# A change to a kernel

A Trainium2 kernel in raw Bass. Each change is traced through the code before it is run; then its result is given, and at the end why.

## The inputs

From the reference program:

~~~python
D_MODEL = 1024
BATCH = 1
SEQ = 512
DEPTH = 4
CTX_LEN = 256
GRID_W = 64
N_MIXERS = 3
EPS = 1e-6
GDN_HEAD_DIM = 128
GDN_QK_HEADS = D_MODEL // GDN_HEAD_DIM
GDN_V_HEADS = 2 * GDN_QK_HEADS
GDN_KEY_DIM = GDN_QK_HEADS * GDN_HEAD_DIM
GDN_VAL_DIM = GDN_V_HEADS * GDN_HEAD_DIM
GDN_CONV_DIM = 2 * GDN_KEY_DIM + GDN_VAL_DIM
GDN_IN_DIM = GDN_CONV_DIM + GDN_VAL_DIM + 4 * GDN_V_HEADS
GDN_CONV_WIDTH = 4
GDN_CHUNK = 64
LRU_WIDTH = D_MODEL
LRU_BLOCKS = 8
LRU_BLOCK = LRU_WIDTH // LRU_BLOCKS
LRU_CONV_WIDTH = 4
LRU_C = 8.0
ATT_HEAD_DIM = 64
ATT_Q_HEADS = D_MODEL // ATT_HEAD_DIM
ATT_KV_HEADS = ATT_Q_HEADS // 4
ATT_GROUP = ATT_Q_HEADS // ATT_KV_HEADS
ATT_Q_DIM = ATT_Q_HEADS * ATT_HEAD_DIM
ATT_KV_DIM = ATT_KV_HEADS * ATT_HEAD_DIM
ATT_IN_DIM = 2 * ATT_Q_DIM + 2 * ATT_KV_DIM
ATT_WINDOW = 128
ATT_BLOCK = 128
ROPE_BASE = 10000.0
N_GDN_LAYERS = (DEPTH + 2) // 3
N_LRU_LAYERS = (DEPTH + 1) // 3
N_ATT_LAYERS = DEPTH // 3
~~~

The reference program's inputs, by name, type and shape:

~~~text
x: float32 [1, 512, 1024]
c: float32 [1, 1024]
ctx: float32 [1, 256, 1024]
c_ctx: float32 [1024]
ada_w: float32 [4, 1024, 3072]
ada_b: float32 [4, 3072]
norm_pre: float32 [4, 1024]
norm_post: float32 [4, 1024]
gdn_w_in: float32 [2, 1024, 6208]
gdn_conv_w: float32 [2, 4, 4096]
gdn_a_log: float32 [2, 2, 16]
gdn_dt_bias: float32 [2, 2, 16]
gdn_g_norm: float32 [2, 128]
gdn_w_out: float32 [2, 2048, 1024]
lru_w_in: float32 [1, 1024, 2048]
lru_conv_w: float32 [1, 4, 1024]
lru_conv_b: float32 [1, 1024]
lru_w_ra: float32 [1, 2, 8, 128, 128]
lru_b_ra: float32 [1, 2, 1024]
lru_w_ri: float32 [1, 2, 8, 128, 128]
lru_b_ri: float32 [1, 2, 1024]
lru_lam: float32 [1, 2, 1024]
lru_w_out: float32 [1, 1024, 1024]
att_w_in: float32 [1, 1024, 2560]
att_sinks: float32 [1, 16]
att_w_out: float32 [1, 1024, 1024]
~~~

## The kernel

This version passes the check below. Parts that the changes do not touch are left out, as marked.

~~~python
from contextlib import ExitStack
import numpy as np
import concourse.bass as bass
from concourse import mybir
F32 = mybir.dt.float32
U32 = mybir.dt.uint32
BF16 = mybir.dt.bfloat16
ACT = mybir.ActivationFunctionType
ALU = mybir.AluOpType
AX = mybir.AxisListType
ds = bass.ds
D = 1024
# ... lines 13 to 16 left out
NT = T // P
# ... lines 18 to 20 left out
PARTS = ((0, CTX), (CTX, T))
GH = 8
# ... lines 23 to 25 left out
AKV, AGRP, AHD, WIN = 4, 4, 64, 128
# ... lines 27 to 67 left out
        self.sem, self.base = entry
        self.per, self.step, self.n = per, step, 0
        entry[1] += loops * per * step
    def at(self, h, k=None):
        k = self.per if k is None else k
        return h * (self.per * self.step) + (self.base + k * self.step)
# ... lines 74 to 83 left out
def build(nc, a):
    ctx = ExitStack()
    with ctx:
# ... lines 87 to 106 left out
        env.ps = ctx.enter_context(nc.psum_tensor("ps", [P, 8, 512], F32))
# ... lines 108 to 117 left out
        for l in range(LAYERS_RUN):
# ... lines 119 to 121 left out
            elif l % 3 == 1:
# ... lines 123 to 152 left out
def carve(env, specs):
    o, out = 0, {}
    for name, shape, *count in specs:
        n = int(np.prod(shape))
        views = []
        for _ in range(count[0] if count else 1):
# ... lines 159 to 161 left out
            elif len(shape) == 3:
# ... lines 163 to 172 left out
def start_phase(env):
# ... lines 174 to 218 left out
    def scalar(act):
# ... lines 220 to 223 left out
        act.copy(env.stat[:, 0, 0:16], c).then_inc(act_s.sem, 1)
# ... lines 225 to 236 left out
def ada_phase(env):
# ... lines 238 to 272 left out
    def scalar(act):
        with act.Fori(0, DEPTH) as h:
            for c in range(NCH):
                act.wait_ge(used.sem, used.at(h, c + 1))
                act.wait_ge(summed.sem, summed.at(h, c + 1 - 2))
                act.copy(v.part[:, c % 2], env.ps[:, c % 2, :]).then_inc(kept.sem, 1)
# ... lines 279 to 305 left out
def norm_phase(env, l):
# ... lines 307 to 340 left out
    def tensor(pe):
        pe.wait_ge(dv.sem, dv.at(0))
        for k in range(KD):
            for s, (t0, t1) in enumerate(((0, CT), (CT, NT))):
                if k >= 2:
                    pe.wait_ge((ev_c, ev_l)[s].sem, (ev_c, ev_l)[s].at(0, k - 1))
                for t in range(t0, t1):
# ... lines 348 to 351 left out
def project(pe, env, slot, banks):
    for b, (t0, t1) in zip(banks, PARTS):
        for k in range(KD):
            mm = pe.matmul(env.ps[:, b, 0:t1 - t0], env.W[:, slot, k, :], env.hT[:, k, t0:t1],
                           start=(k == 0), stop=(k == KD - 1))
    return mm
def ones_sum(pe, env, src, banks):
    for b, (t0, t1) in zip(banks, PARTS):
        mm = pe.matmul(env.ps[:, b, 0:t1 - t0], env.ones, src[:, t0:t1], start=True, stop=True)
    return mm
PADW = T + 6
PAD_AT = (2, 4 + CTX)
CONVW = T + 2
def conv(dve, acc, pad, w, sig, h):
    dve.tensor_scalar(acc[:, 0:CONVW], pad[:, 0:CONVW], w(0), None, ALU.mult).then_inc(sig.sem, 1)
    dve.wait_ge(sig.sem, sig.next(h))
    for j in range(1, 4):
        dve.scalar_tensor_tensor(acc[:, 0:CONVW], pad[:, j:j + CONVW], w(j), acc[:, 0:CONVW],
                                 ALU.mult, ALU.add).then_inc(sig.sem, 1)
        dve.wait_ge(sig.sem, sig.next(h))
class Seq:
    def __init__(self, env, name, keys, step=1, inner=None):
        if name not in env.counted:
            sem = env.ctx.enter_context(env.nc.semaphore(name))
            env.counted[name] = [sem, step]
            env.raised.append((sem, step))
        entry = env.counted[name]
        self.name, self.keys = name, list(keys)
        self.sem, self.base, self.step, self.n = entry[0], entry[1], step, 0
        self.place = {key: i for i, key in enumerate(self.keys)}
        self.units = {key[0] for key in self.keys} if inner is None else set(inner)
        entry[1] += step * len(self.keys)
    def at(self, *key):
        if key not in self.place:
            assert key[0] not in self.units, (self.name, key)
            return self.base
        return self.base + self.step * (self.place[key] + 1)
    def up(self, *key):
        assert self.keys[self.n] == key, (self.name, self.keys[self.n], key)
# ... lines 391 to 399 stand in the diff
COST = {"E": (0.5, 0.15, 0.15, 0.15), "0": (1,) * 8, "1": (2,) * 8, "G": (0.52,) * 3, "t": (0.26,) * 3, "k": (0.26,) * 3}
def fill_plan(last):
    plan, done, uses, before, last_in = {}, {}, [], {}, {}
    for n in range(-2, GU + 1):
        unit, tile = 0 <= n + 1 < GU, n < 2 * GH - 2
        fresh = unit and n >= 0
        short = last and n % 2 == 1
        steps, bank = [], 6
        def add(use, b, lo=0, hi=None):
            cost = COST[use[0]] if use[0] in COST else COST[use[1]] if use[0] in "XVZ" else ((1,), (2,))[int(use[1])]
            hi = len(cost) if hi is None else hi
            if lo == 0:
                before[n, use] = (b, last_in.get(b))
                last_in[b] = (n, use)
            first = max(CT, lo) if use == "G0" and short else lo
            steps.extend((use, i, len(cost), cost[i]) for i in range(first, hi))
        order = (["X1"] if short else ["X0", "X1"]) * tile
        wide = ["V0", "V1"] * fresh + ["Z0"] * (fresh and not last)
        order += (["o1"] if last else ["o0", "o1"]) * (0 <= n - 1 < GU)
        if unit:
            beside = order.pop(0) if tile else wide.pop(0)
            parts = BESIDE_E[8 if beside[1] == "0" else 16]
            for i in range(4):
                add(f"E{i}", bank)
                add(beside, 13 - bank, parts[i], parts[i + 1])
        order += wide
        if n == -2:
            order = ["X0", "X1", "V0", "V1"] + ["Z0"] * (not last) + ["Z1", "x0", "x1"]
        for use in order:
            add(use, bank)
            bank = 13 - bank
        normed = (["x1"] if short else ["x0", "x1"]) * (tile and n > -2)
        at = 0
        for use in normed:
            if fresh and last:
                add("Z1", bank, at, at + 3 - len(normed))
# ... lines 436 to 440 left out
        small = ["G0", "G1"] * tile + ["k0", "k1"] * (tile and n % 2) + ["t0", "t1"] * unit
        for i, use in enumerate(small):
# ... lines 443 to 449 left out
        evenly = sum(step[3] for step in steps if step[0][0] != "t") - sum(FILL[:2])
        share = max(evenly / sum(FILL[2:]), 0.5) + 0.001
        spent, goal, at = 0.0, 0.0, 0
        for p in range(POS):
            goal += 99 if p == POS - 1 else FILL[p] if p < 2 else FILL[p] * share
            here = []
            least = (lambda use: FIRST[use]) if n == -2 else (lambda use: AFTER.get(use[0], 0))
# ... lines 457 to 465 left out
def gdn_phase(env, l, j):
# ... lines 467 to 471 left out
    v = carve(env, [("pad", (2, PADW)), ("acc", (2, CONVW)), ("q", (T,)), ("k", (T,)), ("kS", (T,)), ("sq", (T,)),
                    ("vtok", (NT, P)), ("ktok", (NT, P)), ("sz", (2, T)), ("KK", (NT, P)), ("QK", (NT, P)),
                    ("OT", (2, T)), ("S", (2, P)), ("R", (2, P)), ("V", (2, P)), ("VK", (2, P)), ("offneg", (P,)),
                    ("NAT", (NT, P), 2), ("MF", (NT, P), 2), ("MT", (NT, P), 2), ("QKD", (NT, P), 4),
                    ("Xb", (NT, P), 2), ("NATb", (NT, P), 2), ("Mb", (NT, P), 2), ("MTb", (NT, P), 2), ("NLOb", (NT, P), 2), ("nidb", (P,)),
                    ("ELb", (T,)), ("ERb", (T,)), ("capb", (2, P)), ("table", (3 * NT * 2, 16))])
    XLb, NLLb = ([flat(t).bitcast(BF16)[:, i * T:(i + 1) * T].rearrange("p (c n) -> p c n", c=NT) for t in v.MF] for i in range(2))
    NAT, MF, MT, Xb, NATb, Mb, MTb = v.NAT, v.MF, v.MT, v.Xb, v.NATb, v.Mb, v.MTb
    QKD = [[v.QKD[2 * u + d] for d in range(2)] for u in range(2)]
    qdw = env.W[:, 3:6].rearrange("p a b c -> p (a b c)").rearrange("p (i c n) -> p i c n", i=4, c=NT)
    QD = [[qdw[:, 2 * u + d] for d in range(2)] for u in range(2)]
    plan, done, uses, before = fill_plan(last)
    U = range(GU)
    SLOTS = range(-2, GU + 1)
    TILES = range(-2, 2 * GH - 2)
    BOTH = range(2)
    seq = lambda name, keys, step=1: Seq(env, "gdn_" + name, keys, step)
    t_w = seq("t_w", [("w",)], 16)
    t_ld = seq("t_ld", [(k,) for k in ("dt0", "dt1", "al0", "al1")], 16)
    t_set = seq("t_set", [(k,) for k in ("sgn", "neg", "zero", "wpad", "r1", "r0f", "r0b", "pad", "xb0", "xb1", "el", "er", "erm0", "erm1", "off", "nid",
                                         "capf", "capb", "hot0", "hot1")])
    t_pad = seq("t_pad", [("w",)])
    t_mm = seq("t_mm", [(k,) for k in ("rows", "turn", "total")])
    t_dve = seq("t_dve", [(k,) for k in ("z0", "z1", "abs", "pos", "sp", "g", "gcf", "gcb", "lnb", "hi", "r1", "mid", "r2", "low", "tok0", "tok1",
                                         "kd0", "kd1", "kt0", "kt1", "neg")])
    t_act = seq("t_act", [(k,) for k in ("al", "e1", "l1", "eg", "neg0", "neg1", "kdec", "dch0", "dch1")])
    t_row = seq("t_row", [(d, k) for d in BOTH for k in range(7)], 16)
    wx = seq("w_x", [(n,) for n in TILES], 16)
    wv = seq("w_v", [(m,) for m in U], 16)
    wz = seq("w_z", [(m,) for m in U], 16)
    el = seq("el", [(m, i) for m in U for i in range(6)], 16)
    eg = seq("eg", [(m, d) for m in U for d in BOTH], 16)
    st = seq("st", [(m,) for m in U], 16)
    ad = Seq(env, "gdn_fill_done", uses, inner=range(GU - 2))
    aev = Seq(env, "gdn_fill_kept", uses, inner=range(GU - 2))
    natd = seq("nat", [(m, d) for m in U for d in BOTH])
    natb = seq("natb", [(m, d) for m in U for d in BOTH])
    nlo = seq("nlo", [(m, d, k) for m in U for d in BOTH for k in ("rest", "mid", "low")])
    minit = seq("minit", [(m, d, k) for m in U for d in BOTH for k in "mt"])
    inx = seq("inx", [(m, lv, d) for m in U for lv in range(LEVELS) for d in BOTH])
# ... lines 512 to 520 stand in the diff
    convx = seq("convx", [(n, i) for n in TILES for i in range(4)])
    convv = seq("convv", [(m, i) for m in U for i in range(4)])
    sx = seq("silu_x", [(n, i) for n in TILES for i in range(1 if last and n % 2 else 0, 2)])
    sv = seq("silu_v", [(m, i) for m in U for i in range(2)])
    sqx = seq("sqx", [(n,) for n in TILES])
    xrs = seq("x_rs", [(n,) for n in TILES])
    nrm = seq("nrm", [(n,) for n in TILES])
    kkn = seq("kkn", [(h,) for h in range(GH)])
    ksd = seq("ks", [(h,) for h in range(GH)])
    rks = seq("rks", [(m, s, d) for m in U for s in range(1, NT) for d in BOTH])
    rr = seq("rr", [(m, s, d) for m in U for s in range(1, NT) for d in BOTH])
    rv = seq("rv", [(m, s, d) for m in U for s in range(NT) for d in BOTH])
    out_at = lambda s: not last or s >= CT
    rve = seq("rve", [(m, s, d, k) for m in U for s in range(NT) for d in BOTH for k in "kv" if (s < NT - 1 if k == "k" else out_at(s))])
    ro = seq("ro", [(m, s, d) for m in U for s in range(NT) for d in BOTH])
    rue = seq("rue", [(m, s, d, k) for m in U for s in range(NT) for d in BOTH for k in "so" if (s < NT - 1 if k == "s" else out_at(s))])
    osq = seq("osq", [(m,) for m in U])
    ors = seq("o_rs", [(m,) for m in U])
    og = seq("og", [(m, i) for m in U for i in range(2)])
    ZC, KC_, QC, VC = 4096, 1024, 0, 2048
    BW = [1, 0] + list(range(NT - 1, CT - 1, -1))
    def chunk(d, s):
        return s if d == 0 else BW[s]
    first_seen = {}
    for s_ in range(NT):
        for d_ in BOTH:
            first_seen.setdefault(chunk(d_, s_), (s_, d_))
    def half_cols(t, s, par):
        return t.rearrange("p c (b two s) -> p c b two s", two=2, s=s)[:, :, :, par, :]
    def sc_col(kind, c, m, d):
        return v.table[:, (kind * NT + c) * 2 + d, m:m + 1]
    def unit(d, c):
        return env.ps[:, 2 * d + c // 3, (c % 3) * P:(c % 3 + 1) * P]
    def both_banks(d):
        return env.ps[:, 2 * d:2 * d + 2, 0:384]
    def halves(t):
        return t.rearrange("p (i c) n -> p i (c n)", i=2)
# ... lines 558 to 563 left out
    R0, R1, R2, R3, R4, R5 = (flat(t) for t in (MF[0], MF[1], MT[0], MT[1], NAT[0], NAT[1]))
# ... lines 565 to 573 left out
    def sync(sp):
# ... lines 575 to 608 left out
        for n in SLOTS:
# ... lines 610 to 618 left out
            if n + 1 in TILES:
# ... lines 620 to 630 left out
    def tensor(pe):
        ps = env.ps
        pe.wait_ge(t_pad.sem, t_pad.at("w"))
        project(pe, env, 4, (0, 1)).then_inc(*t_mm.up("rows"))
        def table(p):
# ... lines 636 to 646 left out
            if p == POS - 1:
                pe.wait_ge(t_act.sem, t_act.at("dch1"))
                pe.wait_ge(t_dve.sem, t_dve.at("neg"))
        def fill(n, use, i, steps):
            m, part = max(n + 1, 0), int(use[1])
            b, prev = before[n, use]
            t0, t1 = PARTS[part % 2]
# ... lines 654 to 666 left out
            elif use[0] in "XVZ":
# ... lines 668 to 671 left out
                mm = pe.matmul(ps[:, b, 0:t1 - t0], env.W[:, slot, i, :], env.hT[:, i, t0:t1], start=(i == 0), stop=(i == KD - 1))
            elif use[0] in "ox":
# ... lines 674 to 677 left out
                mm = pe.matmul(ps[:, b, 0:t1 - t0], env.ones, v.sq[:, t0:t1], start=True, stop=True)
            else:
                c = 3 * part + i
                o = ps[:, b, cols(i)]
                if use[0] == "G":
# ... lines 683 to 685 left out
                elif use[0] == "k":
# ... lines 687 to 693 left out
        def levels(m, p, sides=BOTH):
            if p == 2:
                for d in BOTH:
                    pe.wait_ge(natb.sem, natb.at(m, d))
                    pe.wait_ge(mtf.sem, mtf.at(m - 1, d))
# ... lines 699 to 705 left out
            elif p < 15 and p % 2:
                lv = (p - 1) // 2
                s = 1 << lv
                for d in BOTH:
                    pe.wait_ge(inm.sem, inm.at(m, lv - 1, d, "t"))
                    mcol = half_cols(Mb[d], s, d)
                    for c in range(NT):
                        mm = pe.matmul(ps[:, 2 * d, c * 64:(c + 1) * 64].rearrange("p (b s) -> p b s", s=s),
                                       NATb[d][:, c], mcol[:, c], start=True, stop=True)
                    mm.then_inc(*inx.up(m, lv, d))
            elif p < 15:
                lv = (p - 2) // 2
                s = 1 << lv
                for d in BOTH:
                    pe.wait_ge(inxe.sem, inxe.at(m, lv, d))
                    xcol = half_cols(Xb[d], s, d)
                    tcol = half_cols(MTb[d], s, 1 - d)
                    for c in range(NT):
                        pe.matmul(ps[:, 2 * d + 1, c * 64:(c + 1) * 64].rearrange("p (b s) -> p b s", s=s),
                                  MTb[d][:, c], xcol[:, c], start=True, stop=True)
                        mm = pe.matmul(ps[:, 2 * d, c * 64:(c + 1) * 64].rearrange("p (b s) -> p b s", s=s),
                                       Xb[d][:, c], tcol[:, c], start=True, stop=True)
                    mm.then_inc(*iny.up(m, lv, d))
            elif p == 15:
                for d in BOTH:
                    pe.wait_ge(inm.sem, inm.at(m, LEVELS - 1, d, "t"))
                    pe.wait_ge(nlo.sem, nlo.at(m, d, "low"))
                    for c in range(NT):
                        for i, part in enumerate((NATb[d][:, c], v.NLOb[d][:, c], NLLb[d][:, c], v.nidb)):
                            pe.matmul(unit(d, c), part, Mb[d][:, c], start=(i == 0), stop=False)
                        mm = pe.matmul(unit(d, c), env.identb[:], env.identb[:], start=False, stop=True)
                    mm.then_inc(*rf.up(m, "r0", d))
            elif p == 16:
                for d in BOTH:
                    pe.wait_ge(xlo.sem, xlo.at(m, d))
                    for c in range(NT):
# ... lines 742 to 753 stand in the diff
                c = chunk(d, s)
                if p % 3 == 0:
                    pe.wait_ge(rue.sem, rue.at(m, s - 1, d, "o" if out_at(s - 1) else "s"))
                    pe.wait_ge(ksd.sem, ksd.at(m // 2))
                    pe.matmul(ps[:, 4 + d, 0:P], v.kS[:, cols(c)], v.S[:, d], start=True, stop=True).then_inc(*rks.up(m, s, d))
                elif p % 3 == 1:
                    if s == 0:
                        pe.wait_ge(mtf.sem, mtf.at(m, d))
                        pe.wait_ge(aev.sem, aev.at(m - 1, "t1"))
                        pe.wait_ge(rue.sem, rue.at(m - 1, NT - 1, d, "o"))
                    else:
                        pe.wait_ge(rr.sem, rr.at(m, s, d))
                    pe.matmul(ps[:, 4 + d, P:2 * P], MT[d][:, c], v.R[:, d] if s else v.vtok[:, c],
                              start=True, stop=True).then_inc(*rv.up(m, s, d))
                else:
                    pe.wait_ge(rve.sem, rve.at(m, s, d, "v" if out_at(s) else "k"))
                    if s < NT - 1:
                        if s == 0:
                            pe.wait_ge(aev.sem, aev.at(m // 2 * 2 - 1, "k1"))
                        mm = pe.matmul(ps[:, 4 + d, 2 * P:3 * P], v.ktok[:, c], v.VK[:, d], start=True, stop=True)
                    if not out_at(s):
                        mm.then_inc(*ro.up(m, s, d))
                        continue
                    pe.wait_ge(qkd.sem, qkd.at(m, d))
                    if s > 0:
                        pe.wait_ge(qdd.sem, qdd.at(m, d))
                        pe.matmul(ps[:, 4 + d, 3 * P:4 * P], v.S[:, d], QD[m % 2][d][:, c], start=True, stop=False)
                    pe.matmul(ps[:, 4 + d, 3 * P:4 * P], v.V[:, d], QKD[m % 2][d][:, c], start=(s == 0),
                              stop=True).then_inc(*ro.up(m, s, d))
        for n in SLOTS:
            for p in range(POS):
                if n == -2:
                    table(p)
                if n + 1 in U and p >= 2:
                    levels(n + 1, p, BOTH if p < POS - 1 else BOTH[:1])
                if n in U and 1 <= p <= 17:
# ... lines 790 to 792 left out
            if n + 1 in U:
                levels(n + 1, POS - 1, BOTH[1:])
    def scalar(act):
        ps = env.ps
# ... lines 797 to 819 left out
        def keep(n, use):
            m, part = max(n + 1, 0), int(use[1])
            b = before[n, use][0]
            t0, t1 = PARTS[part % 2]
            src = ps[:, b, 0:t1 - t0]
            three = ps[:, b, 0:384].rearrange("p (c n) -> p c n", n=P)
            padded = slice(PAD_AT[part % 2], PAD_AT[part % 2] + t1 - t0)
# ... lines 827 to 831 left out
            elif use[0] == "X":
                act.wait_ge(convx.sem, convx.at(n - 1, 3))
                act.copy(v.pad[:, 0, padded], src).then_inc(*aev.up(n, use))
            elif use[0] == "V":
                act.wait_ge(convv.sem, convv.at(m - 1, 3))
                act.wait_ge(ad.sem, ad.at(n - 1, "t1"))
                act.copy(v.pad[:, 1, padded], src).then_inc(*aev.up(n, use))
            elif use[0] == "Z":
                act.wait_ge(og.sem, og.at(m - 2, 1))
                act.activation(v.sz[:, m % 2, t0:t1], src, ACT.Silu).then_inc(*aev.up(n, use))
            elif use[0] == "G":
                if n % 2 == 0:
                    act.wait_ge(natd.sem, natd.at(n + 1, 1))
                else:
                    act.wait_ge(qkd.sem, qkd.at(n, 1))
                c = CT if part == 0 and q_from(n) else 0
                act.copy((v.KK if n % 2 == 0 else v.QK)[:, 3 * part + c:3 * part + 3], three[:, c:3]).then_inc(*aev.up(n, use))
            elif use[0] == "k":
                act.wait_ge(ro.sem, ro.at(n, NT - 2, 1))
                act.copy(v.ktok[:, 3 * part:3 * part + 3], three).then_inc(*aev.up(n, use))
            elif use[0] == "t":
                act.wait_ge(rr.sem, rr.at(n, NT - 1, 1))
                act.copy(v.vtok[:, 3 * part:3 * part + 3], three).then_inc(*aev.up(n, use))
            else:
                if use[0] == "x" and (part == 0 or q_from(n)):
                    hold(env, act)
                    act.preload_act_table_set(LNEXP)
                sc, e = (1.0 / P, 0) if use[0] == "o" else (1.0, 0) if n % 2 == 0 else (float(P), 1)
                act.activation(v.sq[:, t0:t1], src, ACT.Ln, scale=sc, bias=env.epsc[:, e:e + 1]).then_inc(*aev.up(n, use))
                if part == 1:
                    act.wait_ge(aev.sem, aev.at(n, use))
                    done_sig = ors.up(n - 1) if use[0] == "o" else xrs.up(n)
                    lo = LO if use[0] == "o" else q_from(n)
                    act.activation(v.sq[:, lo:T], v.sq[:, lo:T], ACT.Exp, scale=-0.5).then_inc(*done_sig)
        def levels(m, p):
            for d in BOTH:
                if p == 2:
                    act.wait_ge(natd.sem, natd.at(m, d))
                    act.copy(NATb[d], NAT[d]).then_inc(*natb.up(m, d))
                elif p < 15 and p % 2:
                    lv = (p - 1) // 2
                    s = 1 << lv
                    act.wait_ge(inx.sem, inx.at(m, lv, d))
                    act.copy(half_cols(Xb[d], s, d),
                             ps[:, 2 * d, 0:384].rearrange("p (c b s) -> p c b s", c=NT, s=s)).then_inc(*inxe.up(m, lv, d))
                elif p == 15:
                    act.wait_ge(rf.sem, rf.at(m, "r0", d))
                    act.copy(halves(Xb[d]), both_banks(d)).then_inc(*rev.up(m, 0, d))
# ... lines 880 to 885 stand in the diff
                act.wait_ge(rv.sem, rv.at(m, s, d))
                if s < NT - 1:
                    act.activation(v.VK[:, d], ps[:, 4 + d, P:2 * P], ACT.Copy,
                                   scale=sc_col(KDEC, c, m, d)).then_inc(*rve.up(m, s, d, "k"))
                if out_at(s):
                    act.copy(v.V[:, d], ps[:, 4 + d, P:2 * P]).then_inc(*rve.up(m, s, d, "v"))
        def silu_x(n):
            h = (n + 2) // 2
            act.wait_ge(convx.sem, convx.at(n, 3))
            act.wait_ge(ad.sem, ad.at(n - 1, "G1"))
            if n % 2 == 0:
                act.wait_ge(ad.sem, ad.at(n - 1, "k1"))
                act.wait_ge(ksd.sem, ksd.at(h - 1))
            else:
                act.wait_ge(qdd.sem, qdd.at(n, 1))
            for i, (t0, t1) in enumerate(PARTS):
                if t0 < q_from(n):
                    continue
                act.activation((v.k if n % 2 == 0 else v.q)[:, t0:t1], v.acc[:, 0, t0 + 2 * i:t1 + 2 * i],
                               ACT.Silu).then_inc(*sx.up(n, i))
        def silu_v(m):
            act.wait_ge(convv.sem, convv.at(m, 3))
            for i, (t0, t1) in enumerate(PARTS):
                act.activation(v.pad[:, 1, PAD_AT[i]:PAD_AT[i] + t1 - t0], v.acc[:, 1, t0 + 2 * i:t1 + 2 * i],
                               ACT.Silu).then_inc(*sv.up(m, i))
        for n in SLOTS:
            m = n + 1
            for p in range(POS):
                if n == -2:
                    table(p)
                if m in U and p >= 2:
                    levels(m, p)
                if n in U and p % 3 == 1 and p <= 16:
                    values(n, p // 3)
                if p == 9 and n in TILES:
                    silu_x(n)
                if p == 14 and m in U:
# ... lines 923 to 929 stand in the diff
        ps = env.ps
        dve.memset(sgn, 1.0).then_inc(*t_set.up("sgn"))
        dve.wait_ge(t_set.sem, t_set.at("sgn"))
        dve.memset(sgn[64:P], -1.0).then_inc(*t_set.up("neg"))
        dve.memset(env.stat[:, 6, 1:3], 0.0).then_inc(*t_set.up("zero"))
        dve.memset(wpad, 0.0).then_inc(*t_set.up("wpad"))
        dve.wait_ge(t_set.sem, t_set.at("wpad"))
        dve.wait_ge(t_w.sem, t_w.at("w"))
        dve.tensor_copy(wpad.rearrange("p k (g x) -> p k g x", g=4)[:, :, :, 0:16],
                        wraw.rearrange("p k (g x) -> p k g x", g=4)).then_inc(*t_pad.up("w"))
        dve.memset(R3[0:64], 1.0).then_inc(*t_set.up("r1"))
        dve.wait_ge(t_set.sem, t_set.at("r1"))
        dve.memset(R3[0:32].rearrange("p (c n) -> p c n", n=P)[:, :, 0:1], 0.0).then_inc(*t_set.up("r0f"))
        dve.memset(R3[32:64].rearrange("p (c n) -> p c n", n=P)[:, :, P - 1:P], 0.0).then_inc(*t_set.up("r0b"))
        dve.memset(v.pad, 0.0).then_inc(*t_set.up("pad"))
        dve.memset(Xb[0], 0.0).then_inc(*t_set.up("xb0"))
        dve.memset(Xb[1], 0.0).then_inc(*t_set.up("xb1"))
        dve.memset(v.ELb, 1.0).then_inc(*t_set.up("el"))
        dve.memset(v.ERb, 1.0).then_inc(*t_set.up("er"))
        dve.wait_ge(t_set.sem, t_set.at("er"))
        for d in BOTH:
            dve.memset(v.ERb[32 * d:32 * d + 3], -1.0).then_inc(*t_set.up(f"erm{d}"))
        dve.tensor_scalar(v.offneg, env.ident, -1.0, None, ALU.add).then_inc(*t_set.up("off"))
        dve.tensor_scalar(v.nidb, env.ident, -1.0, None, ALU.mult).then_inc(*t_set.up("nid"))
        dve.tensor_copy(v.capb[:, 0], env.cap_f).then_inc(*t_set.up("capf"))
        dve.tensor_copy(v.capb[:, 1], env.cap_b).then_inc(*t_set.up("capb"))
        dve.tensor_copy(hot[:, 0], env.ident[:, P - 1:P].broadcast_to([P, P])).then_inc(*t_set.up("hot0"))
        dve.tensor_copy(hot[:, 1], env.ident[:, 0:1].broadcast_to([P, P])).then_inc(*t_set.up("hot1"))
        dve.wait_ge(t_mm.sem, t_mm.at("rows"))
        dve.wait_ge(t_ld.sem, t_ld.at("al1"))
        for i, (t0, t1) in enumerate(PARTS):
            dve.tensor_scalar(R0[:, t0:t1], ps[:, i, 0:t1 - t0], sgn, dtc, ALU.mult, ALU.add).then_inc(*t_dve.up(f"z{i}"))
        dve.wait_ge(t_dve.sem, t_dve.at("z1"))
        dve.scalar_tensor_tensor(R1, R0, -1.0, R0, ALU.mult, ALU.max).then_inc(*t_dve.up("abs"))
        dve.wait_ge(t_dve.sem, t_dve.at("abs"))
        dve.tensor_scalar(R0, R0, 0.0, None, ALU.max).then_inc(*t_dve.up("pos"))
# ... lines 966 to 999 left out
        dve.tensor_scalar(tab[:, NEG], tab[:, NEG], -1.0, None, ALU.mult).then_inc(*t_dve.up("neg"))
        dve.wait_ge(t_dve.sem, t_dve.at("neg"))
        convt = env.vec[:, 2 + j, :].rearrange("p (w t) -> p w t", w=4)
        def conv(i, tile, sig, key, lo):
            col = lambda w: convt[:, w, tile:tile + 1]
            acc, pad = v.acc[:, i], v.pad[:, i]
            lo = lo + 2 if lo else 0
            dve.tensor_scalar(acc[:, lo:CONVW], pad[:, lo:CONVW], col(0), None, ALU.mult).then_inc(*sig.up(key, 0))
            for w in range(1, 4):
                dve.wait_ge(sig.sem, sig.at(key, w - 1))
                dve.scalar_tensor_tensor(acc[:, lo:CONVW], pad[:, lo + w:w + CONVW], col(w), acc[:, lo:CONVW],
                                         ALU.mult, ALU.add).then_inc(*sig.up(key, w))
        def levels(m, p):
            if p == 1:
                for d in BOTH:
                    dve.wait_ge(kkn.sem, kkn.at(m // 2))
                    dve.wait_ge(aev.sem, aev.at(m - 1, ("E1", "E3")[d]))
                    dve.wait_ge(nlo.sem, nlo.at(m - 1, d, "low"))
                    dve.tensor_tensor(NAT[d], v.KK, QKD[m % 2][d], ALU.mult).then_inc(*natd.up(m, d))
            elif p < 15:
                lv = (p - 2) // 2
                s = 1 << lv
                for d in BOTH:
                    wide = lambda t: t.rearrange("p (b s) -> p b s", s=s).unsqueeze(1).broadcast_to([P, NT, 64 // s, s])
                    bank = lambda b: ps[:, b, 0:384].rearrange("p (c b s) -> p c b s", c=NT, s=s)
                    if lv == 0:
                        dve.wait_ge(minit.sem, minit.at(m, d, "t"))
                        dve.wait_ge(inx.sem, inx.at(m, 0, d))
                        src_m, src_t = bank(2 * d), bank(2 * d + 1)
                    else:
                        dve.wait_ge(iny.sem, iny.at(m, lv, d))
                        src_m, src_t = bank(2 * d + 1), bank(2 * d)
                    hold(env, dve)
                    dve.copy_predicated(half_cols(Mb[d], s, d), wide(env.m4[:, d, lv]), src_m).then_inc(*inm.up(m, lv, d, "m"))
                    hold(env, dve)
                    dve.copy_predicated(half_cols(MTb[d], s, 1 - d), wide(env.m4[:, 1 - d, lv]), src_t).then_inc(*inm.up(m, lv, d, "t"))
            elif p == 16:
# ... lines 1037 to 1047 stand in the diff
                    dve.tensor_tensor(QKD[m % 2][d][:, c:NT], QKD[m % 2][d][:, c:NT], v.QK[:, c:NT], ALU.mult).then_inc(*qkd.up(m, d))
        def scan(m, p):
            s = p // 3
            for d in BOTH:
                c = chunk(d, s)
                if p % 3 == 0:
                    dve.wait_ge(rks.sem, rks.at(m, s, d))
                    dve.scalar_tensor_tensor(v.R[:, d], ps[:, 4 + d, 0:P], sc_col(NEG, c, m, d), v.vtok[:, c],
                                             ALU.mult, ALU.add).then_inc(*rr.up(m, s, d))
                else:
                    dve.wait_ge(ro.sem, ro.at(m, s, d))
                    if s == 0:
                        dve.tensor_copy(v.S[:, d], ps[:, 4 + d, 2 * P:3 * P]).then_inc(*rue.up(m, s, d, "s"))
                    elif s < NT - 1:
                        dve.scalar_tensor_tensor(v.S[:, d], v.S[:, d], sc_col(DCH, c, m, d), ps[:, 4 + d, 2 * P:3 * P],
                                                 ALU.mult, ALU.add).then_inc(*rue.up(m, s, d, "s"))
                    if not out_at(s):
                        continue
                    ot = v.OT[:, m % 2, cols(c)]
                    if s == LO // P and d == 0:
                        dve.wait_ge(st.sem, st.at(m - 2))
                    if first_seen[c] == (s, d):
                        dve.tensor_copy(ot, ps[:, 4 + d, 3 * P:4 * P]).then_inc(*rue.up(m, s, d, "o"))
                    else:
                        dve.tensor_tensor(ot, ot, ps[:, 4 + d, 3 * P:4 * P], ALU.add).then_inc(*rue.up(m, s, d, "o"))
        def finish(m):
            ot = v.OT[:, m % 2, LO:T]
            dve.wait_ge(ors.sem, ors.at(m))
            dve.scalar_tensor_tensor(ot, ot, env.vec[:, 1, GN_ROW + j:GN_ROW + j + 1], v.sq[:, LO:T],
                                     ALU.mult, ALU.mult).then_inc(*og.up(m, 0))
            dve.wait_ge(og.sem, og.at(m, 0))
            dve.wait_ge(aev.sem, aev.at(vz(m - 1), "Z1"))
            dve.tensor_tensor(ot, ot, v.sz[:, m % 2, LO:T], ALU.mult).then_inc(*og.up(m, 1))
        for n in SLOTS:
            m = n + 1
            for p in range(POS):
                if p == 0 and n % 2 and m in U:
                    dve.wait_ge(aev.sem, aev.at(n - 1, "G1"))
                    dve.tensor_tensor(v.KK, v.KK, v.offneg.unsqueeze(1).broadcast_to([P, NT, P]), ALU.mult).then_inc(*kkn.up(m // 2))
                if m in U and (p in (1, 17) or (p >= 2 and p % 2 == 0)):
                    levels(m, p)
                if n in U and 2 <= p <= 17 and p % 3 != 1:
                    scan(n, p)
                if p == 7 and n in TILES:
                    h = (n + 2) // 2
                    dve.wait_ge(aev.sem, aev.at(n, "X1"))
                    dve.wait_ge(sx.sem, sx.at(n - 1, 1))
                    conv(0, h + (8 if n % 2 == 0 else 0), convx, n, q_from(n))
                if p == 9 and n - 1 in U:
                    finish(n - 1)
                if p == 13 and m in U:
                    dve.wait_ge(aev.sem, aev.at(vz(n), "V1"))
                    dve.wait_ge(sv.sem, sv.at(m - 1, 1))
                    conv(1, 16 + m, convv, m, 0)
                if p == 15 and n in TILES:
                    t = v.k if n % 2 == 0 else v.q
                    dve.wait_ge(xrs.sem, xrs.at(n))
                    lo = q_from(n)
                    dve.tensor_tensor(t[:, lo:T], t[:, lo:T], v.sq[:, lo:T], ALU.mult).then_inc(*nrm.up(n))
    def gpsimd(pool):
        pool.wait_ge(t_set.sem, t_set.at("hot1"))
        pool.wait_ge(t_dve.sem, t_dve.at("neg"))
        idb = env.ident.unsqueeze(1).broadcast_to([P, NT, P])
        for n in SLOTS:
# ... lines 1112 to 1120 stand in the diff
                    pool.tensor_tensor(NAT[d], NAT[d], NATb[d], ALU.subtract).then_inc(*nlo.up(m, d, "rest"))
                    pool.wait_ge(nlo.sem, nlo.at(m, d, "rest"))
                    pool.tensor_copy(v.NLOb[d], NAT[d]).then_inc(*nlo.up(m, d, "mid"))
                    pool.wait_ge(nlo.sem, nlo.at(m, d, "mid"))
                    pool.tensor_tensor(NLLb[d], NAT[d], v.NLOb[d], ALU.subtract).then_inc(*nlo.up(m, d, "low"))
            if n in TILES:
                t = v.k if n % 2 == 0 else v.q
                pool.wait_ge(sx.sem, sx.at(n, 1))
                pool.wait_ge(og.sem, og.at(n - 1, 0))
                lo = q_from(n)
                pool.tensor_tensor(v.sq[:, lo:T], t[:, lo:T], t[:, lo:T], ALU.mult).then_inc(*sqx.up(n))
            if m in U:
                pool.wait_ge(nrm.sem, nrm.at(n if n % 2 else n - 1))
                pool.wait_ge(eg.sem, eg.at(m, 1))
                for d in BOTH:
                    qd = flat(QD[m % 2][d])[:, LO:T]
                    pool.tensor_tensor(qd, qd, v.q[:, LO:T], ALU.mult).then_inc(*qdd.up(m, d))
            if n % 2 and m in U:
                pool.wait_ge(rks.sem, rks.at(n, NT - 1, 1))
                pool.wait_ge(nrm.sem, nrm.at(n - 1))
                pool.tensor_copy(v.kS, v.k).then_inc(*ksd.up(m // 2))
            if n in U:
                pool.wait_ge(rue.sem, rue.at(n, NT - 1, 1, "o"))
                pool.wait_ge(nrm.sem, nrm.at(n))
                pool.wait_ge(og.sem, og.at(n - 1, 0))
                ot = v.OT[:, n % 2, LO:T]
                pool.tensor_tensor(v.sq[:, LO:T], ot, ot, ALU.mult).then_inc(*osq.up(n))
    return dict(sync=sync, tensor=tensor, scalar=scalar, vector=vector, gpsimd=gpsimd)
def lru_phase(env, l):
    a = env.a
    j = 0
    v = carve(env, [("pad", (PADW,), 2), ("acc", (CONVW,), 2), ("sg", (T,), 2), ("gt", (T,), 2), ("lam", (7, 16)), ("h0", (T,)), ("h1", (T,)),
                    ("r", (2, T), 2), ("i", (2, T), 2), ("t", (2, T), 2), ("a", (2, T), 2), ("gw", (4, P), 2)])
    N = range(LRU_N)
    seq = lambda name, keys, step=1: Seq(env, "lru_" + name, keys, step)
    per = lambda *inner: [(n,) + k for n in N for k in inner]
# ... lines 1157 to 1179 left out
    def u_part(n, i):
        t0, t1 = PARTS[i]
        return v.acc[n % 2][:, ACC_AT[i]:ACC_AT[i] + t1 - t0]
# ... lines 1183 to 1212 left out
        ps = env.ps
# ... lines 1214 to 1235 left out
    def scalar(act):
        ps = env.ps
# ... lines 1238 to 1242 left out
        def keep_u(n):
            act.wait_ge(ud.sem, ud.at(n))
            act.wait_ge(cv.sem, cv.at(n - 2, 3))
            for i, (t0, t1) in enumerate(PARTS):
                act.copy(v.pad[n % 2][:, PAD_AT[i]:PAD_AT[i] + t1 - t0], ps[:, i, 0:t1 - t0]).then_inc(*pad.up(n, i))
        keep_u(0)
        act.wait_ge(lamd.sem, lamd.at(0))
        for n in N:
            act.wait_ge(zd.sem, zd.at(n))
            act.wait_ge(og.sem, og.at(n - 2, 1))
            for i, (t0, t1) in enumerate(PARTS):
                act.activation(v.sg[n % 2][:, t0:t1], ps[:, 2 + i, 0:t1 - t0], ACT.Silu).then_inc(*sgd.up(n, i))
            for g in range(4):
# ... lines 1256 to 1259 left out
                for i, (t0, t1) in enumerate(PARTS):
                    act.activation((v.r, v.i)[g % 2][n % 2][:, g // 2, t0:t1], ps[:, 4 + 2 * (g % 2) + i, 0:t1 - t0], ACT.Sigmoid,
# ... lines 1262 to 1273 left out
    def vector(dve):
# ... lines 1275 to 1317 left out
        def recur(n):
# ... lines 1319 to 1328 left out
            rev = lambda x, t0, t1: x[:, t0:t1][:, ::-1]
            dve.tensor_tensor_scan(rev(v.h1, 0, CTX), rev(A[:, 1], 0, CTX), rev(B[:, 1], 0, CTX), 0.0,
                                   ALU.mult, ALU.add).then_inc(*scn.up(n, 1))
            dve.wait_ge(scn.sem, scn.at(n, 1))
            dve.tensor_tensor_scan(rev(v.h1, CTX, T), rev(A[:, 1], CTX, T), rev(B[:, 1], CTX, T),
# ... lines 1334 to 1345 left out
    def gpsimd(pool):
        for n in N:
            for d in range(2):
                pool.wait_ge(sig.sem, sig.at(n, 2 * d + 1, 1))
                for i, (t0, t1) in enumerate(PARTS):
                    x = v.i[n % 2][:, d, t0:t1]
# ... lines 1352 to 1363 left out
        spent, goal, at = 0.0, 0.0, 0
# ... lines 1365 to 1377 left out
def att_phase(env, l):
# ... lines 1379 to 1386 left out
    seq = lambda name, keys, step=1: Seq(env, "att_" + name, keys, step)
    G = range(AKV)
    TILES = range(AKV * NT)
# ... lines 1390 to 1392 left out
    before = {}
    for g in G:
        for i, use in enumerate(ATT_USES):
# ... lines 1396 to 1403 left out
    blocks_of = [(n, i) for n in TILES for i in range(len(blocks(n % NT)))]
    skl = seq("sink_ld", [("all",)], 16)
    cst = seq("cst", [(k,) for k in ("band", "dup0", "dup1", "pdup0", "pdup1")])
    wkv = seq("w_kv", [(g, i) for g in G for i in range(2)], 16)
    wq = seq("w_q", [(g, u) for g in G for u in range(2)], 16)
    wz = seq("w_z", [(g, u) for g in G for u in range(2)], 16)
    st = seq("st", [(g,) for g in G], 16)
    ad = seq("fill_done", [(g, use) for g in G for use in ATT_USES])
    aev = seq("fill_act", [(g, use) for g in G for use in ATT_USES if use not in on_dve])
    dev = seq("fill_dve", [(g, use) for g in G for use in ATT_USES if use in on_dve])
    cosd = seq("cos", [(g, u) for g in G for u in range(2)])
    rad = seq("rope", [(g, k) for g in G for k in ("k", 0, 1)])
    szd = seq("silu_z", [(g,) for g in G])
# ... lines 1417 to 1420 left out
    sed = seq("sink_arg", [(n,) for n in TILES])
    esd = seq("sink_exp", [(n,) for n in TILES])
    den = seq("den", [(n, k) for n in TILES for k in ("sum", "rec")])
    nrm = seq("prob", [(n, r) for n in TILES for r in range(AGRP)])
    tp = seq("turn", blocks_of)
    te = seq("turned", blocks_of)
    pv = seq("values", [(n,) for n in TILES])
    og = seq("gated", [(n,) for n in TILES])
# ... lines 1429 to 1446 left out
    def sync(sp):
        wk = a["att_w_in"][j].rearrange("(k p) n -> p k n", p=P)
        def load(g, kind):
# ... lines 1450 to 1452 left out
            for u in range(2):
# ... lines 1454 to 1456 left out
                elif kind == "Z":
# ... lines 1458 to 1462 left out
        for g in G:
# ... lines 1464 to 1475 left out
    def tensor(pe):
        ps = env.ps
        pe.wait_ge(cst.sem, cst.at("pdup1"))
        def fill(g, use, i, end):
# ... lines 1480 to 1484 left out
            if use[0] in "KQZ":
# ... lines 1486 to 1489 left out
                t0, t1 = PARTS[int(use[-1])]
                mm = pe.matmul(ps[:, b, 0:t1 - t0], env.W[:, slot, i, :], env.hT[:, i, t0:t1], start=(i == 0), stop=(i == KD - 1))
            elif use == "vt":
                mm = pe.transpose(ps[:, b, i * AHD:(i + 1) * AHD], v.kv[AHD:P, i * P:(i + 1) * P], env.ident[AHD:P, AHD:P])
            elif use[0] == "k":
# ... lines 1495 to 1561 left out
    def scalar(act):
        ps = env.ps
        def keep(g, use):
            act.wait_ge(ad.sem, ad.at(g, use))
            src = evict_source(use)
            if use[0] == "K":
                act.wait_ge(ad.sem, ad.at(g - 1, "vt"))
                act.copy(v.kv[:, lanes(use)], src).then_inc(*aev.up(g, use))
            elif use[0] == "Q":
                act.wait_ge(sc.sem, sc.at(ATT_STEP * (g - 1) - 1, 1))
                act.activation(v.q[g % 2][:, int(use[1]), lanes(use)], src, ACT.Copy, scale=SC).then_inc(*aev.up(g, use))
            elif use == "kd0":
                act.wait_ge(sc.sem, sc.at(ATT_STEP * (g - 1) - 1, 1))
                act.copy(v.k[g % 2][:, 0:CTX], src).then_inc(*aev.up(g, use))
            elif use == "vt":
                act.wait_ge(pv.sem, pv.at(NT * (g - 1) - 1))
                act.copy(v.vt[g % 2], ps[:, fill_bank(use), 0:NT * AHD].rearrange("p (t e) -> p t e", t=NT)).then_inc(*aev.up(g, use))
            else:
                act.wait_ge(og.sem, og.at(NT * (g - 1) - 1))
                act.copy(v.sz[g % 2][:, int(use[1]), lanes(use)], src).then_inc(*aev.up(g, use))
# ... lines 1582 to 1596 left out
        for p in SLOTS:
            if p in PAIRS:
                exps(p)
            for third in range(3):
# ... lines 1601 to 1603 left out
                for n, i in turns_at(p, third):
                    act.wait_ge(tp.sem, tp.at(n, i))
                    act.wait_ge(pv.sem, pv.at(n - 2))
                    act.copy(v.pt[n % 2][:, i], ps[:, 4, :]).then_inc(*te.up(n, i))
# ... lines 1608 to 1612 left out
        ps = env.ps
# ... lines 1614 to 1675 left out
    def gpsimd(pool):
        for g in G:
# ... lines 1678 to 1691 left out
def out_phase(env, l):
# ... lines 1693 to 1706 left out
    seq = lambda name, keys, step=1: Seq(env, "out_" + name, keys, step)
# ... lines 1708 to 1743 left out
        ps = env.ps
# ... lines 1745 to 1781 left out
    def scalar(act):
        ps = env.ps
        for n in range(4):
            act.wait_ge(gbm.sem, gbm.at(n))
            act.copy(gb[:, n // 2, (n % 2) * 512:(n % 2 + 1) * 512], ps[:, 4 + n, :]).then_inc(*gbe.up(n))
        drawn = [ysq.base, xsq.base]
        for stage, n in order:
# ... lines 1789 to 1799 left out
            elif stage == "X":
# ... lines 1801 to 1813 left out
    def vector(dve):
        ps = env.ps
# ... lines 1816 to 1822 left out
        for stage, n in order:
# ... lines 1824 to 1841 left out
            elif stage == "X":
# ... lines 1843 to 1876 left out
~~~

## The check

Each version is built for the chip and then run in the instruction-level simulator with its race detector on. The run must end, and the outputs must be finite and agree with the reference within bounds. A version can fail by a data race, a semaphore race, a deadlock, NaN or inf, wrong values, a read of memory that it has not written, or a refusal by the build. The simulator fills memory that was never written with NaN and refuses most reads of bytes that still belong to an earlier tile. The race detector takes semaphore waits and drains, with what follows from them, as order. Queue order serves between TensorE's matmuls and transposes, except in the row-tile case below; on another engine it does not order a compute instruction's write after an earlier compute instruction's read, whatever the distance. It also counts as data races, when nothing orders them, two engines on one PSUM bank and 32-partition quadrant, reads included; two matmuls from different row tiles of one tiling mode into one bank and quadrant; and two Pool instructions in which different Q7 cores both read or both write the same 16 partitions, the cores being counted from each operand's start partition. A wait on an engine's compute instruction covers its earlier compute instructions. Most reads of SBUF or PSUM bytes last written under another tensor's name are refused, padding included.

## Change 1, to the kernel above

~~~diff
--- before.py
+++ after.py
@@ -391,9 +391,9 @@
         self.n += 1
         return self.sem, self.step
 GU = 2 * GH
-POS = 18
-FILL = (9, 9, 4, 5, 5, 4, 5, 5, 3, 5, 5, 4, 5, 5, 4, 5, 6)
-AFTER = {"x": 12, "G": 15, "k": 15, "t": POS - 1}
+POS = 19
+FILL = (9, 9, 4, 5, 5, 4, 5, 5, 3, 5, 5, 4, 5, 5, 4, 3, 5, 5)
+AFTER = {"x": 12, "G": 16, "k": 16, "t": POS - 1}
 FIRST = {"X0": 0, "X1": 1, "V0": 2, "V1": 4, "Z0": 6, "Z1": 8, "x0": 12, "x1": 12, "G0": 16, "G1": 16}
 SPLIT = {2: (8,), 4: (5, 6, 8), 6: (4, 5, 6, 7, 8)}
 BESIDE_E = {8: (0, 2, 4, 6, 8), 16: (0, 1, 2, 3, 8)}
@@ -512,9 +512,10 @@
     inxe = seq("inxe", [(m, lv, d) for m in U for lv in range(1, LEVELS) for d in BOTH])
     iny = seq("iny", [(m, lv, d) for m in U for lv in range(1, LEVELS) for d in BOTH])
     inm = seq("inm", [(m, lv, d, k) for m in U for lv in range(LEVELS) for d in BOTH for k in "mt"])
-    rf = seq("rf", [(m, k, d) for m in U for k in ("r0", "t1", "t2") for d in BOTH])
-    rev = seq("rev", [(m, i, d) for m in U for i in range(2) for d in BOTH])
+    rf = seq("rf", [(m, k, d) for m in U for k in ("r0", "t1", "t2", "t3") for d in BOTH])
+    rev = seq("rev", [(m, i, d) for m in U for i in range(3) for d in BOTH])
     xlo = seq("xlo", [(m, d) for m in U for d in BOTH])
+    m1 = seq("m1", [(m, d) for m in U for d in BOTH])
     mtf = seq("mtf", [(m, d) for m in U for d in BOTH])
     qkd = seq("qkd", [(m, d) for m in U for d in BOTH])
     qdd = seq("qdd", [(m, d) for m in U for d in BOTH])
@@ -742,12 +743,19 @@
                         pe.matmul(unit(d, c), Xb[d][:, c], MTb[d][:, c], start=True, stop=False)
                         mm = pe.matmul(unit(d, c), XLb[d][:, c], MTb[d][:, c], start=False, stop=True)
                     mm.then_inc(*rf.up(m, "t1", d))
-            else:
-                for d in sides:
+            elif p == 17:
+                for d in BOTH:
                     pe.wait_ge(rev.sem, rev.at(m, 1, d))
+                    pe.wait_ge(m1.sem, m1.at(m, d))
                     for c in range(NT):
                         mm = pe.matmul(unit(d, c), Xb[d][:, c], Mb[d][:, c], start=False, stop=True, skip_group_check=True)
                     mm.then_inc(*rf.up(m, "t2", d))
+            else:
+                for d in sides:
+                    pe.wait_ge(rev.sem, rev.at(m, 2, d))
+                    for c in range(NT):
+                        mm = pe.matmul(unit(d, c), Xb[d][:, c], MTb[d][:, c], start=True, stop=True)
+                    mm.then_inc(*rf.up(m, "t3", d))
         def scan(m, p):
             s = p // 3 if p != 1 else 0
             for d in BOTH:
@@ -880,6 +888,9 @@
                 elif p == 16:
                     act.wait_ge(rf.sem, rf.at(m, "t1", d))
                     act.copy(halves(Mb[d]), both_banks(d)).then_inc(*rev.up(m, 1, d))
+                elif p == 17:
+                    act.wait_ge(rf.sem, rf.at(m, "t2", d))
+                    act.copy(halves(MTb[d]), both_banks(d)).then_inc(*rev.up(m, 2, d))
         def values(m, s):
             for d in BOTH:
                 c = chunk(d, s)
@@ -923,7 +934,7 @@
                     silu_v(m)
                 for use in done[n, p]:
                     keep(n, use)
-                if p == 16 and m in U:
+                if p == 17 and m in U:
                     hold(env, act)
                     act.preload_act_table_set(LNEXP)
     def vector(dve):
@@ -1037,11 +1048,15 @@
                 for d in BOTH:
                     dve.wait_ge(rev.sem, rev.at(m, 0, d))
                     dve.tensor_tensor(halves(XLb[d]), both_banks(d), halves(Xb[d]), ALU.subtract).then_inc(*xlo.up(m, d))
+            elif p == 17:
+                for d in BOTH:
+                    dve.wait_ge(rf.sem, rf.at(m, "t1", d))
+                    dve.wait_ge(rv.sem, rv.at(m - 1, NT - 1, d))
+                    dve.tensor_tensor(halves(MT[d]), halves(MTb[d]), both_banks(d), ALU.add).then_inc(*m1.up(m, d))
             else:
                 for d in BOTH:
-                    dve.wait_ge(rf.sem, rf.at(m, "t2", d))
-                    dve.wait_ge(rv.sem, rv.at(m - 1, NT - 1, d))
-                    dve.tensor_tensor(halves(MT[d]), halves(MTb[d]), both_banks(d), ALU.add).then_inc(*mtf.up(m, d))
+                    dve.wait_ge(rf.sem, rf.at(m, "t3", d))
+                    dve.tensor_tensor(halves(MT[d]), halves(MT[d]), both_banks(d), ALU.add).then_inc(*mtf.up(m, d))
                 for d in BOTH:
                     dve.wait_ge(aev.sem, aev.at(m - 1 if m % 2 == 0 else m - 2, "G1"))
                     c = LO // P
@@ -1112,9 +1127,8 @@
             m = n + 1
             if m in U:
                 for d in BOTH:
-                    pool.wait_ge(rf.sem, rf.at(m - 1, "t2", d))
+                    pool.wait_ge(rf.sem, rf.at(m - 1, "t3", d))
                     pool.tensor_copy(Mb[d], idb).then_inc(*minit.up(m, d, "m"))
-                    pool.wait_ge(mtf.sem, mtf.at(m - 1, d))
                     pool.tensor_copy(MTb[d], idb).then_inc(*minit.up(m, d, "t"))
                 for d in BOTH:
                     pool.wait_ge(natb.sem, natb.at(m, d))
~~~

### Trace

1. The diff, hunk by hunk.
   - `POS` goes 18 to 19, `FILL` 17 to 18 entries, and the `AFTER` thresholds of G and k go 15 to 16.
   - `rf` gains `"t3"`, `rev` gains index 2, and a new semaphore `m1` is made.
   - PE: p 17 (t2) also waits `m1`. A new p 18 does t3 = `Xb`, `MTb` into `unit(d, c)`, which is banks 2d and 2d+1.
   - ACT: a new p 17 copies those banks to `MTb[d]` and raises `rev` 2.
   - ACT: the table preload moves from p 16 to p 17.
   - DVE: a new p 17 writes `MT = MTb + banks` and raises `m1`. The last branch now does `MT += banks` after t3.
   - Pool: the `minit` writes wait t3 of m-1, and the `mtf` wait before `MTb` goes.

2. Positions and counts. `fill_plan` indexes `FILL[p]` for p below `POS - 1` = 18, and the new tuple has 18 entries: 9, 9, 4, 5, 5, 4, 5, 5, 3, 5, 5, 4, 5, 5, 4, 3, 5, 5. The index holds. DVE calls `levels` for p in (1, 17) or an even p from 2, so p = 18 enters by parity and takes the `else` branch, while p = 17 takes the new one. On PE, p = 18 is `POS - 1`, so it runs d = 0 there and d = 1 in the call after the position loop. ACT reaches p 17 with an odd p not below 15, and falls to its new arm.

3. Order of `Seq.up`. Within one unit, `rf` keys run r0, t1, t2, t3, each for d = 0 then 1; PE raises them in that order at p 15, 16, 17, 18. `rev` runs 0, 1, 2 on ACT at p 15, 16, 17. `m1` runs d = 0, 1 on DVE. The asserts and the counts agree.

4. `MTb`: who writes and who reads it now? PE t1 reads it at p 16, DVE `m1` reads it at p 17, ACT overwrites it at p 17, and PE t3 reads it at p 18. Can ACT write before DVE has read? ACT waits `rf` t2, and PE's t2 stands behind `pe.wait_ge(m1.sem, m1.at(m, d))`. So DVE's read is complete. t3 waits `rev` 2. Pool's next `MTb` write waits t3 of m-1, which follows `rev` 2 and `m1`, so the removed `mtf` wait has a chain in its place. `Mb` is last read by t2, before t3 on the PE queue; the Trainium skill states that matmuls start and complete in program order.

5. `MT[d]`: `m1` writes it after t1, where before it was written after t2. The previous unit's scan reads it in the `rv` matmuls, the last being s = NT-1 = 5 at p 16. `dve.wait_ge(rv.sem, rv.at(m - 1, NT - 1, d))` sits before the write. The next scan's s = 0 waits `mtf`, and the second add waits t3, which follows t2, which follows `m1`; the read-modify-write on DVE is ordered by a semaphore. This is closed.

6. Banks 2d and 2d+1 from t1 onward. For d = 0 these are banks 0 and 1, for d = 1 banks 2 and 3, all 128 partitions, so all four quadrants. The accesses are:
   - PE t1 writes and raises `rf` t1.
   - ACT p 16: `act.wait_ge(rf.sem, rf.at(m, "t1", d))`, then `act.copy(halves(Mb[d]), both_banks(d))`, raising `rev` 1.
   - DVE p 17: `dve.wait_ge(rf.sem, rf.at(m, "t1", d))`, the `rv` wait, then `tensor_tensor(halves(MT[d]), halves(MTb[d]), both_banks(d), ALU.add)`.
   - PE t2 writes after both `rev` 1 and `m1`.
   - ACT p 17 reads after t2; PE t3 writes after `rev` 2; DVE p 18 reads after t3.
   Every pair except one is chained. What puts the ACT p 16 read before or after the DVE p 17 read?

7. Test of that pair at the first unit, m = 0 (n = -1). `rv.at(-1, 5, d)` has key[0] = -1, which is not in the units, so `at` returns the base and orders nothing that belongs to this unit. What remains is `rf` t1, which is the very event that frees ACT. After t1 d = 0, ACT starts its copy of banks 0 and 1, and DVE starts its add over banks 0 and 1. DVE's previous level step, p 16, waits `rev.at(m, 0, d)`, the ACT copy at p 15, which comes before the copy in question. No DVE line of n = -1 between p 16 and p 17 waits on ACT's `rev` 1: `conv` is at p 13, the norm at p 15, and `scan` needs n in U. ACT's copy waits nothing from DVE's p 17 either.

8. Could a chain through PE close it? PE's wait on `rev` 1 stands at t2, and t2 itself waits for `m1`, so it lies after the DVE read. For later units, such as m = 7, DVE's `rv` wait covers the PE instructions up to scan p 16; those contain t1, and possibly a fill that waits on an ACT eviction. The fill wait lines are left out, so those trips are not decided here. Unit 0 needs no such line.

9. Do two reads count? By the check they do: two engines on one bank and quadrant, reads included. The Trainium skill says the same of silicon: a ScalarE read with a VectorE read on one bank × 32-partition quadrant raises the collision and mostly returns wrong data. The older step at p 16 shows the contrast, as DVE there waits `rev` 0 before reading what ACT copies.

10. The rest, briefly. t3 uses `start=True` on banks whose last readers, ACT `rev` 2 and DVE `m1`, are both behind it. The t1 and t2 start flags are untouched. The next unit's first PE level waits `mtf` of m-1, so the final DVE read is over before the banks are reused. The operands are legal: ACT and DVE read PSUM, and DVE takes one PSUM input per add. No space is added beyond one semaphore.

11. Weighing. The new `MTb` and `MT` lifetimes are chained. The ACT copy of t1 and the DVE add over t1 both leave from `rf` t1 with nothing between them, on banks 0 to 3, already in unit 0 and on every schedule. The forecast is a PSUM bank conflict reported as a data race.

Verdict before the run: it fails with a data race (chance of passing: 4 in 100).

### Result

The version failed with a data race.

~~~text
PsumBankConflict: PSUM bank conflict (core 0): DVE READ(ps) and the earlier Activation READ(ps) both use PSUM bank 0, partitions 0-31, and nothing orders them: the earlier instruction is Activation instruction #93 and engine DVE is only synchronized with Activation instructions through #92.
Prior Instruction I-23627 : ACT TensorCopy wait:S[gdn_rf]>=4 out=[dt.bfloat16@arena_set+45360:[[60704, 128], [1, 768]]] in=[dt.float32@ps_set:[[4096, 128], [512, 2], [1, 384]]]  update:S[gdn_rev]++1
Current Instruction I-29820 : DVE TensorTensor wait:S[gdn_rv]>=1 out=[dt.float32@arena_set+16536:[[30352, 128], [1, 768]]] in=[dt.bfloat16@arena_set+46896:[[60704, 128], [1, 768]], dt.float32@ps_set:[[4096, 128], [512, 2], [1, 384]]] op=AluOpType.add  update:S[gdn_m1]++1
~~~

## Trying a fix

Steps 6 to 9 found it. Activation #93, raising `gdn_rev`, is the p 16 `Mb` copy; the DVE add raising `gdn_m1` is the p 17 read, ordered only through #92. A repair must put `rev` 1 before that add; `rev` 1 already follows `rf` t1, so it replaces that wait.

~~~diff
--- before.py
+++ after.py
@@ -1051,5 +1051,5 @@
             elif p == 17:
                 for d in BOTH:
-                    dve.wait_ge(rf.sem, rf.at(m, "t1", d))
+                    dve.wait_ge(rev.sem, rev.at(m, 1, d))
                     dve.wait_ge(rv.sem, rv.at(m - 1, NT - 1, d))
                     dve.tensor_tensor(halves(MT[d]), halves(MTb[d]), both_banks(d), ALU.add).then_inc(*m1.up(m, d))
~~~

ACT finishes its copy of each side before DVE reads those banks, and t1 still precedes through ACT. No cycle arises: the ACT copy waits only for t1, while t2 and ACT's p 17 copy come after `m1`. Counts stay unchanged. ACT raises `rev` in order, and index 2 is raised after `m1`. The remaining risk is a second fault in left-out fill or preload lines, or values outside the bounds after the extra correction. Chance of passing: 84 in 100.

The patched version passed the check.

The run confirms that the wait on `rev` 1 closes the fault and that no second one shows; the patched version was not run on a chip. The patch cures the fault. It puts the DVE add of each side d behind the ACT copy of that side, and so also behind ACT's earlier instructions; the missing order of the two reads was the conflict itself. The word "must" in the try is too strong: a wait on `m1` before the ACT copy at p 16 would also have ordered the two reads, though it was not run. That no cycle arises rests partly on left-out lines, because the ACT copy stands behind earlier ACT instructions whose waits are not all printed; the patched run ended, which bears it out. Every other part of the change stays. No other printed place has the slip.

## Why change 1 failed

The rule comes from the message and the stated check: two engines on one PSUM bank and quadrant conflict when nothing orders them, reads included. In the passing kernel the DVE add waited `rf` t2, and t2 waited `rev` 1 on PE, so it followed the ACT copy. The Trainium skill's PSUM page measures a ScalarE read with a VectorE read there as `PSUM_COLLISION` with wrong data, so a chip whose reads overlap would be harmed (not run).

The trace in hindsight. Steps 6 to 8 decided it: at m = 0 they left nothing but `rf` t1 before both reads.

The first result confirms the pair, the bank and the engines. It does not decide the later units, which step 8 left open because the fill waits are left out. Of the fill plan, step 2 checks only the index into `FILL`; the effect of `AFTER` on the plan rests partly on left-out lines. The patched version keeps the change's plan and passes, so the plan needed no mending for the check. Steps 4 and 5, on `MTb` and `MT`, agree with that pass.

To carry over. When a change lets two engines access one PSUM bank and quadrant, even if both only read, look for a wait or a chain of waits that puts one access before the other. A matmul signal that frees both orders neither against the other. Test the chain at the first unit too, where waits on the previous unit fall to the base.
